# A change to a kernel

A Trainium2 kernel in Tile. Each change is traced through the code before it is run; then its result is given, and at the end why.

## The inputs

From the reference program:

~~~python
D_MODEL = 2048
BATCH = 1
SEQ = 1024
DEPTH = 1
MIX_WIDTH = D_MODEL
DA_HEADS = 8
DA_HEAD_DIM = 64
DA_WIDTH = DA_HEADS * 2 * DA_HEAD_DIM
GDN_HEADS = 8
GDN_HEAD_DIM = 128
GDN_WIDTH = GDN_HEADS * GDN_HEAD_DIM
CONV_K = 4
GDN_CHUNK = 64
Q_BLOCK = 128
REL_BUCKETS = 32
REL_MAX_DIST = 128
RMS_EPS = 1e-6
NEG_INF = -1e30
IN_COLS = 4 * DA_WIDTH + 4 * GDN_WIDTH + 2 * GDN_HEADS
kernel_name = "hymba_diffattn_gdn_hybrid"
_drawn_inputs = setup_inputs
def setup_inputs(seed: int = 0) -> dict:
    key = jax.random.key(seed)
    ks = jax.random.split(key, 16)
    f32 = jnp.float32
    x = jax.random.normal(ks[0], (BATCH, SEQ, D_MODEL), f32)
    norm_w = 1.0 + 0.02 * jax.random.normal(ks[1], (DEPTH, D_MODEL), f32)
    w_in = jax.random.normal(ks[2], (DEPTH, D_MODEL, IN_COLS), f32) * (D_MODEL ** -0.5)
    w_out = jax.random.normal(ks[3], (DEPTH, MIX_WIDTH, D_MODEL), f32) * (MIX_WIDTH ** -0.5)
    lambda_q1 = 0.1 * jax.random.normal(ks[4], (DEPTH, DA_HEAD_DIM), f32)
    lambda_k1 = 0.1 * jax.random.normal(ks[5], (DEPTH, DA_HEAD_DIM), f32)
    lambda_q2 = 0.1 * jax.random.normal(ks[6], (DEPTH, DA_HEAD_DIM), f32)
    lambda_k2 = 0.1 * jax.random.normal(ks[7], (DEPTH, DA_HEAD_DIM), f32)
    da_subln_w = 1.0 + 0.02 * jax.random.normal(ks[8], (DEPTH, 2 * DA_HEAD_DIM), f32)
    rel_bias = 0.5 * jax.random.normal(ks[9], (REL_BUCKETS, DA_HEADS), f32)
    conv_w = jax.random.normal(ks[10], (DEPTH, CONV_K, 3 * GDN_WIDTH), f32) * (CONV_K ** -0.5)
    a_log = jnp.log(jax.random.uniform(ks[11], (DEPTH, GDN_HEADS), f32, 1.0, 16.0))
    dt_bias = 0.1 * jax.random.normal(ks[12], (DEPTH, GDN_HEADS), f32)
    gdn_norm_w = 1.0 + 0.02 * jax.random.normal(ks[13], (DEPTH, GDN_HEAD_DIM), f32)
    final_norm_w = 1.0 + 0.02 * jax.random.normal(ks[14], (D_MODEL,), f32)
    return {"x": x, "norm_w": norm_w, "w_in": w_in, "w_out": w_out,
            "lambda_q1": lambda_q1, "lambda_k1": lambda_k1, "lambda_q2": lambda_q2, "lambda_k2": lambda_k2,
            "da_subln_w": da_subln_w, "rel_bias": rel_bias, "conv_w": conv_w, "a_log": a_log,
            "dt_bias": dt_bias, "gdn_norm_w": gdn_norm_w, "final_norm_w": final_norm_w}
def setup_inputs(seed=0):
    import zlib
    import numpy as np
    out = dict(_drawn_inputs(seed))
    spreads = {}
    factors = {'norm_w': 3.085,
     'lambda_k1': 5.876,
     'lambda_q2': 6.25,
     'da_subln_w': 8.0,
     'dt_bias': 8.0,
     'gdn_norm_w': 8.0,
     'final_norm_w': 2.785}
    for name, (base, spread) in spreads.items():
        noise = np.random.default_rng([zlib.crc32(name.encode()), seed]).standard_normal(out[name].shape)
        drawn = base * np.exp(spread * noise) if base else spread * noise
        out[name] = __import__('jax').numpy.asarray(drawn.astype(out[name].dtype))
    for name, factor in factors.items():
        out[name] = (out[name] * factor).astype(out[name].dtype)
    return out
~~~

## The kernel

This version passes the check below. Parts that the changes do not touch are left out, as marked.

~~~python
import math
from contextlib import ExitStack
import numpy as np
import concourse.bass as bass
import concourse.tile as tile
from concourse import mybir
from concourse.masks import make_identity
from concourse._compat import with_exitstack
F32 = mybir.dt.float32
F32R = mybir.dt.float32r
F16 = mybir.dt.float16
BF16 = mybir.dt.bfloat16
# ... lines 13 to 19 left out
D = 2048
H = 8
P = 128
NT = T // P
ND = D // P
NH = ND // 2
# ... lines 26 to 50 left out
blocked = set()
def parts_of(name, block):
    if name not in blocked:
        return [name]
    if isinstance(block, int):
        block = block,
    return [f"{name}@{i}" for i in (range(4) if block is None else block)]
class Op:
    def __init__(self, eng, name, fn, args, kw):
        block = kw.pop("block", None)
# ... lines 61 to 64 left out
        self.ins = [k for v in self.aps for k in parts_of(v.name, block)]
        self.psum = {v.name for v in self.aps if v.space == PSUM}
        self.outs = parts_of(self.out.name, block)
        if isinstance(kw.get("accum_out"), bass.AP):
            self.outs.append(kw["accum_out"].name)
    def cost(self):
# ... lines 71 to 81 left out
        if self.eng == "dve":
            if self.name == "tensor_reduce":
                n = free_len(kw["in_"])
            if self.name in ("tensor_copy", "tensor_scalar", "memset") and all(i.space != PSUM for i in self.aps):
# ... lines 86 to 98 left out
class Choice:
    def __init__(self, *ops, lean=0.0):
        self.ops, self.lean = ops, lean
# ... lines 102 to 111 left out
class Copy:
# ... lines 113 to 116 left out
class Lane:
    def __init__(self, name):
        self.name, self.tasks, self.head = name, [], None
    def push(self, task):
        self.tasks.append(task)
    def advance(self):
        moved = False
        while self.tasks:
            if self.head is not None:
# ... lines 126 to 134 left out
class Planner:
    def __init__(self, tc, lanes):
        self.tc, self.nc = tc, tc.nc
        self.free = dict(pe=0.0, act=0.0, dve=0.0, pool=0.0, queue=0.0, dma=0.0)
        self.wr, self.rd, self.base, self.after = {}, {}, {}, {}
        self.pending, self.nw, self.nr = [], {}, {}
        self.lanes = [Lane(n) for n in lanes]
        self.gone = 0.0
# ... lines 143 to 149 left out
    def touch(self, name):
        name = name.partition("@")[0]
        if name in self.after:
            prev, base = self.after[name]
            if prev is not None:
# ... lines 155 to 164 left out
            del self.after[name]
# ... lines 166 to 175 left out
    def ready(self, op):
        return max(self.free[op.eng], self.due(op))
    def due(self, op):
        t = 0.0
        if op.eng in SELF:
            name, lo, hi, end = self.recent.get(op.eng, ("", 0, 0, 0.0))
            for v in op.aps:
                if v.name == name:
                    a, b = span(v)
                    if a <= hi and lo <= b:
# ... lines 186 to 198 left out
    def pick(self, op):
# ... lines 200 to 202 left out
        for o in op.ops:
            t = self.ready(o)
            end = t + o.cost() + (op.lean if o is op.ops[0] else 0.0)
            if best is None or end < best[2]:
                best = o, t, end
        return best[:2]
    def do(self, op):
# ... lines 210 to 212 left out
        if LOG is not None:
            LOG.append((op.eng, op.name, t0, t1, op.line, t0 - self.free[op.eng], op.ins, op.outs))
        self.free[op.eng] = t1
# ... lines 216 to 222 left out
    def dma(self, out, in_):
        self.pending.append(Copy(out, in_))
        self.nw[out.name] = self.nw.get(out.name, 0) + 1
        self.nr[in_.name] = self.nr.get(in_.name, 0) + 1
    def dma_ready(self, d):
# ... lines 228 to 230 left out
        return max(self.free["queue"], self.ring[0], self.freed(o, "dma"), self.seen(self.wr.get(i, {}), "dma"),
                   self.seen(self.wr.get(o, {}), "dma"), self.seen(self.rd.get(o, {}), "dma"))
    def start(self, d):
# ... lines 234 to 240 left out
        self.free["queue"] = t0 + q
        size = free_len(d.out) * d.out.shape[0] * 4
        t1 = max(t0 + q + 0.65, self.free["dma"]) + max(size / 360e3, 0.05)
        if LOG is not None:
            LOG.append(("dma", o, t0, t1, 0, i, (), ()))
        self.free["dma"] = t1
# ... lines 247 to 251 left out
    def run(self, stop):
        while True:
            while any([lane.advance() for lane in self.lanes]):
# ... lines 255 to 258 left out
            for k, d in enumerate(self.pending):
# ... lines 260 to 267 left out
            busy = 0.0 if busy > self.free["pe"] + margin else self.free["pe"] + 0.2
            for lane in self.lanes:
                if isinstance(lane.head, (Op, Choice)):
# ... lines 271 to 275 left out
            if best is None:
                raise RuntimeError("every lane waits: " + str([(n.name, n.head) for n in self.lanes]))
            self.now = max(self.now, at)
            if isinstance(best, Copy):
# ... lines 280 to 283 left out
class Pool:
    def __init__(self, plan, stack, base=None, **kw):
# ... lines 286 to 288 left out
        self.base = plan.gone if base is None else base
        stack.callback(self.close)
    def tile(self, shape, dt, name, bufs=1):
        h = self.hist.setdefault(name, [])
        t = self.pool.tile(shape, dt, name=name, bufs=bufs)
        self.plan.after[t.name] = (h[-bufs] if len(h) >= bufs else None, {"": self.base})
        h.append(t.name)
        return t
    def close(self):
        plan = self.plan
        for h in self.hist.values():
            for k in h:
                while plan.nw.get(k) or plan.nr.get(k):
                    plan.start(next(d for d in plan.pending if k in (d.out.name, d.in_.name)))
                plan.gone = max(plan.gone, plan.last(k))
ORDER = (("A11", "B11"), ("S2", "T2"), ("S3", "T3"), ("S1", "T1"), ("A12", "B21"), ("A22", "T4"), ("S4", "B22"))
ENGINES = ("PE", "Activation", "DVE", "Pool", "SP")
@with_exitstack
def hybrid_trunk(ctx: ExitStack, tc: tile.TileContext, a, out):
    nc = tc.nc
    plan = Planner(tc, ("drain", "follow", "outputs", "weights", "tails", "keys", "lead", "products"))
    drain, follow, outputs, weights_, tails, keys, lead, main = plan.lanes
    pe, act, dve, pool = plan.engines
    dma = plan.dma
    cst = Pool(plan, ctx, name="cst", bufs=1)
    dram = Pool(plan, ctx, name="dram", bufs=1, space=DRAM)
    def scratch(name, shape):
        return dram.tile(shape, F32, name)
    def small(name, shape, dt=F32):
        return cst.tile(shape, dt, name)
    ident = small("ident", [P, P])
    make_identity(nc, ident)
    ones = small("ones", [P, P])
    mhalf = small("mhalf", [P, NT])
    for t, v in ((ones, 1.0), (mhalf, -0.5)):
        plan.do(pool.memset(t, v))
    gdn_w = small("gdn_w", [P, 1])
    sub_w = small("sub_w", [P, 1])
    w_in, w_out = a["w_in"][0], a["w_out"][0]
    x = a["x"][0]
    w_v = w_in.rearrange("(a p) c -> p a c", p=P)
    kd = [scratch(f"kd{h}", [P, T]) for h in range(H)]
    ed = [scratch(f"ed{h}", [P, NT, P]) for h in range(H)]
    u12d = [scratch(f"u12d{h}", [64, NT, 64]) for h in range(H)]
    khd = [scratch(f"khd{h}", [P, NT, P]) for h in range(H)]
    n12d = [scratch(f"n12d{h}", [64, NT, 64]) for h in range(H)]
    ad = scratch("ad", [H, NT, 2, 64, 64])
    ud = scratch("ud", [H, NT, 2, 64, 64])
    td = scratch("td", [H, NT, 2, 64, 64])
    grow = scratch("grow", [H * NT, P])
    mixed = [scratch(f"mixed{i}", [P, H, T]) for i in range(2)]
    qd = [scratch(f"qd{h}", [P, 3, T]) for h in range(H)]
    kdh = [scratch(f"kdh{h}", [P, T]) for h in range(H)]
    kdl = [scratch(f"kdl{h}", [P, T]) for h in range(H)]
    vdh = [scratch(f"vdh{h}", [P, NT, P]) for h in range(H)]
    vdl = [scratch(f"vdl{h}", [P, NT, P]) for h in range(H)]
    gd = [scratch(f"gd{h}", [P, T]) for h in range(H)]
    zd = [scratch(f"zd{h}", [P, T]) for h in range(H)]
    bvec = [scratch(f"bvec{h}", [P, VPITCH]) for h in range(H)]
    done = set()
    box = {}
    def when(*keys):
        return lambda: all(k in done for k in keys)
    def junk(n):
        return cst.tile([P, D // 2], BF16, "jkw")[:, :n]
    def silu2(y, th):
        yield act.activation(th, y, AF.Tanh, scale=0.5)
        yield dve.scalar_tensor_tensor(out=y, in0=th, scalar=1.0, in1=y, op0=ALU.add, op1=ALU.mult)
    def split(hi, lo, src, lean=None):
        yield act.activation(hi, src, AF.Copy)
        ops = [e.tensor_tensor(out=lo, in0=src, in1=f32(hi), op=ALU.subtract) for e in (dve, pool)]
        yield ops[0] if lean is None else Choice(*ops, lean=lean)
    right = ctx.enter_context(ExitStack())
    ph1 = ctx.enter_context(ExitStack())
    def rpool(stack, name):
        return Pool(plan, stack, name=name, bufs=1, side="right", reuse_waits="tile")
    hp = Pool(plan, ph1, name="hp", bufs=1)
    wp = Pool(plan, ph1, name="wp", bufs=1)
    hb = {n: (hp.tile([P, NH, 512], F16, f"{n}h"), hp.tile([P, NH, 512], F16, f"{n}l"))
          for n in ("B11", "T2", "T3", "T1", "B21", "T4", "B22")}
    blocked.clear()
    blocked.update(t.name for pair in hb.values() for t in pair)
    ps = Pool(plan, ctx, name="ps", bufs=1, space=PSUM)
    BANKS = 4
    def bank():
        return ps.tile([P, 512], F32, "bank", BANKS)
    def wide():
        return ps.tile([P, 512], F32, "prod", 2)
    side_free = [True]
    def side_bank():
        yield lambda: side_free[0]
        side_free[0] = False
        return ps.tile([P, 512], F32, "side")
    def side_done():
        side_free[0] = True
    def pow2_floor(dst, src):
        yield pool.tensor_tensor(out=dst, in0=src, in1=mhalf[:, :free_len(dst)], op=ALU.pow)
        yield dve.tensor_scalar(out=dst.bitcast(I32), in0=dst.bitcast(I32), scalar1=0x7F800000, scalar2=None,
                                op0=ALU.bitwise_and)
# ... lines 388 to 394 stand in the diff
        half_d = [slice(k * (D // 2), (k + 1) * (D // 2)) for k in range(2)]
        def load(m):
            if m >= 4:
# ... lines 398 to 411 stand in the diff
        yield dve.tensor_reduce(out=nmx[:, 0:1], in_=nw16, axis=AX.X, op=ALU.max)
        yield dve.tensor_reduce(out=nmx[:, 1:2], in_=nw16, axis=AX.X, op=ALU.min, negate=True)
        yield dve.tensor_tensor(out=nmx[:, 0:1], in0=nmx[:, 0:1], in1=nmx[:, 1:2], op=ALU.max)
        pt = wide()
        yield pe.transpose(out=pt[:1, :P], in_=nmx[:, 0:1], identity=ident)
        big = xs.tile([1, 1], F32, "big")
        yield dve.tensor_reduce(out=big, in_=pt[:1, :P], axis=AX.X, op=ALU.max)
        yield dve.tensor_scalar(out=big, in0=big, scalar1=1e-18, scalar2=2.0 ** -7, op0=ALU.max, op1=ALU.mult)
        yield dve.tensor_tensor(out=big, in0=big, in1=big, op=ALU.mult)
        yield pe.matmul(pt[:, :1], ones[:1], big, start=True, stop=True)
        hsq = xs.tile([P, 1], F32, "hsq")
        yield dve.tensor_copy(hsq, pt[:, :1])
        hsc = xs.tile([P, 1], F32, "hsc")
        yield from pow2_floor(hsc, hsq)
        yield dve.reciprocal(hun, hsc)
# ... lines 427 to 432 stand in the diff
                    yield act.activation(junk(D // 2), xt[tb][:, sl], AF.Square, accum_out=ss[:, k:k + 1])
                ms = xs.tile([P, 1], F32, "ms", 2)
                yield dve.tensor_tensor(out=ms, in0=ss[:, 0:1], in1=ss[:, 1:2], op=ALU.add)
                yield dve.tensor_scalar(out=ms, in0=ms, scalar1=1.0 / D, scalar2=EPS, op0=ALU.mult, op1=ALU.add)
                r = rs[tb] = xs.tile([P, 1], F32, "rs", 4)
                yield pool.tensor_tensor(out=r, in0=ms, in1=mhalf[:, 0:1], op=ALU.pow)
                yield pool.tensor_tensor(out=r, in0=r, in1=hsc, op=ALU.mult)
            for k, sl in enumerate(half_d):
                for tb in pair:
# ... lines 442 to 551 stand in the diff
        yield from pow2_floor(abs_, f2)
        yield act.activation(abst[:, :, :16], abw, AF.Copy, scale=abs_)
        yield dve.scalar_tensor_tensor(out=abst[:, :, 16:], in0=abw, scalar=abs_, in1=abst[:, :, :16],
# ... lines 555 to 561 stand in the diff
            yield when(("cols", i))
            cs = slice(i * P, (i + 1) * P)
            for m, (n, g, r) in enumerate(NARROW):
                bh, bl = hb[n]
                c0 = (r * 4 + i) * 32
                for k in range(NH):
                    yield pe.matmul(pt[:, c0:c0 + 32], bh[:, k, cs], abst[:, g * NH + k], start=m < 3 and k == 0,
                                    stop=False, block=i)
                    yield pe.matmul(pt[:, c0:c0 + 16], bl[:, k, cs], abst[:, g * NH + k, :16], start=False,
                                    stop=m != 2 and k == NH - 1, block=i)
        done.add("narrow")
# ... lines 573 to 582 stand in the diff
    issued, drained = [0], [0]
    W_LEAN = 0.5
    def weights():
        cur = None
        for j in range(len(jobs) + 1):
            nxt = {"j": j} if j < len(jobs) else None
            cols = jobs[j][0] if nxt is not None else None
            def load(n):
                c, g = {"A11": (0, 0), "A12": (0, 1), "A21": (1, 0), "A22": (1, 1)}[n]
                t = nxt[n] = wp.tile([P, NH, P], F32, "raw", 6)
                dma(t, w_v[:, g * NH:(g + 1) * NH, cols[c]:cols[c] + P])
            def square(n, k):
                return act.activation(junk(D // 2).rearrange("p (a c) -> p a c", a=NH), nxt[n], AF.Square,
                                      accum_out=nxt["ssq"][:, k:k + 1])
            def scaled(n, c):
                return act.activation(nxt[n], nxt[n], AF.Copy, scale=nxt["s"][:, c:c + 1])
            def wsplit(st, idx):
                g = 7 * st["j"] + idx
                yield lambda: issued[0] >= g - 2
                n = ORDER[idx][0]
                hi = wp.tile([P, NH, P], F16, "whi", 3)
                lo = wp.tile([P, NH, P], F16, "wlo", 3)
                yield act.activation(hi, st[n], AF.Copy)
                yield Choice(*(e.tensor_tensor(out=lo, in0=st[n], in1=hi, op=ALU.subtract) for e in (dve, pool)),
                             lean=1.0)
                ready_w[g] = hi, lo
            def either(**kw):
                ops = [e.tensor_tensor(**kw) for e in (dve, pool)]
                return Choice(*ops, lean=W_LEAN) if nxt["j"] == 0 else ops[1]
            if j == 0:
                yield when("loads")
            for i in range(7):
                if cur is not None and i < 5:
                    yield from wsplit(cur, i + 2)
                if nxt is None:
                    continue
                if i == 0:
                    nxt["ssq"] = wp.tile([P, 4], F32, "ssq", 2)
                    load("A11")
                elif i == 1:
                    load("A21")
                    yield square("A11", 0)
                elif i == 2:
                    nxt["S1"] = wp.tile([P, NH, P], F32, "raw", 6)
                    load("A12")
                    yield square("A21", 2)
                elif i == 3:
                    load("A22")
                    yield square("A12", 1)
                elif i == 4:
                    yield square("A22", 3)
                elif i == 5:
                    pt = yield from side_bank()
                    yield pe.matmul(pt[:, :4], ones, nxt["ssq"], start=True, stop=True)
                    f2 = wp.tile([P, 2], F32, "f2", 2)
                    yield dve.tensor_reduce(out=f2, in_=pt[:, :4].rearrange("p (b k) -> p b k", b=2), axis=AX.X,
                                            op=ALU.add)
                    side_done()
                    yield dve.tensor_scalar(out=f2, in0=f2, scalar1=2.0 ** -28, scalar2=1e-37, op0=ALU.mult,
                                            op1=ALU.max)
                    s = wp.tile([P, 2], F32, "sc", 2)
                    yield from pow2_floor(s, f2)
                    un = wp.tile([P, 4], F32, "un", 2)
                    yield dve.reciprocal(un[:, 0:2], s)
                    yield dve.scalar_tensor_tensor(out=un[:, 2:3], in0=s[:, 0:1], scalar=jobs[j][3], in1=un[:, 1:2],
                                                   op0=ALU.mult, op1=ALU.mult)
                    yield dve.tensor_tensor(out=un[:, 3:4], in0=un[:, 0:1], in1=hun, op=ALU.mult)
                    nxt["s"], nxt["u"], nxt["back"] = s, un[:, 3:4], un[:, 2:3]
                    state[j] = nxt
                    yield scaled("A11", 0)
                    yield scaled("A21", 1)
                    yield from wsplit(nxt, 0)
                    yield scaled("A22", 1)
                    yield either(out=nxt["S1"], in0=nxt["A21"], in1=nxt["A22"], op=ALU.add)
                    s2 = nxt["S2"] = wp.tile([P, NH, P], F32, "raw", 6)
                    yield either(out=s2, in0=nxt["S1"], in1=nxt["A11"], op=ALU.subtract)
                    nxt["S3"] = nxt["A21"]
                    yield either(out=nxt["S3"], in0=nxt["A11"], in1=nxt["A21"], op=ALU.subtract)
                    yield scaled("A12", 0)
                else:
                    yield from wsplit(nxt, 1)
                    nxt["S4"] = nxt["S2"]
                    yield either(out=nxt["S4"], in0=nxt["A12"], in1=nxt["S2"], op=ALU.subtract)
# ... lines 666 to 668 left out
    def ev_tile(name):
        flags = users.get(name, [])
        yield lambda: all(flags)
        users[name] = []
        return box["kp" if name == "U1" else "ev"].tile([P, 512 + HALO], F32, name)
    def consume(name, task):
# ... lines 675 to 680 left out
        outputs.push(run())
    def early():
        tiles = [wide(), wide()]
        for i in range(4):
            yield when(("cols", i))
            cs = slice(i * P, (i + 1) * P)
            for g, pt in enumerate(tiles):
                yield lambda: g in ready_w
                w, b = ready_w[g], hb[ORDER[g][1]]
                for k in range(NH):
                    yield pe.matmul(pt[:, cs], w[0][:, k], b[0][:, k, cs], start=k == 0, stop=False, block=i)
                    yield pe.matmul(pt[:, cs], w[0][:, k], b[1][:, k, cs], start=False, stop=False, block=i)
                    yield pe.matmul(pt[:, cs], w[1][:, k], b[0][:, k, cs], start=False, stop=k == NH - 1, block=i)
                if i == 3:
                    issued[0] += 1
                    drain.push(collect(0, g, pt))
    def products():
        yield from early()
        for j in range(len(jobs)):
            for idx in range(7):
# ... lines 701 to 704 left out
                w, b = ready_w.pop(g), hb[ORDER[idx][1]]
# ... lines 706 to 711 left out
                drain.push(collect(j, idx, pt))
    acc_ = {}
    def collect(j, idx, pt):
# ... lines 715 to 719 left out
        def add(dst, other):
            return dve.scalar_tensor_tensor(out=dst[:, HALO:], in0=pt, scalar=u, in1=other[:, HALO:], op0=ALU.mult,
                                            op1=ALU.add)
        def rescale(t):
            return act.activation(t[:, HALO:], t[:, HALO:], AF.Copy, scale=back)
        def halo(dst, src):
            yield pool.memset(src[:, :HALO], 0.0)
            yield pool.tensor_copy(dst[:, 1:HALO], src[:, 512 + 1:])
        if idx == 0:
            q = acc_["q"] = yield from ev_tile("q")
            yield act.activation(q[:, HALO:], pt, AF.Copy, scale=u)
# ... lines 731 to 761 left out
        elif idx == 5:
# ... lines 763 to 786 left out
    def aux(dt=F32):
        return box["ev"].tile([P, 512], dt, "c0")
    def decay():
        with ExitStack() as st:
# ... lines 791 to 803 left out
            pt = bank()
            yield pe.transpose(out=pt[:, :96], in_=cw, identity=ident[:96, :96])
            yield dve.tensor_copy(cwT, pt[:, :96])
            yield when("narrow")
# ... lines 808 to 830 left out
            pt = bank()
# ... lines 832 to 834 left out
            pt = bank()
# ... lines 836 to 838 left out
            pt = bank()
            yield pe.transpose(out=pt[:64, :P], in_=Gf, identity=ident)
# ... lines 841 to 846 left out
            yield dve.tensor_tensor(out=wj, in0=gl, in1=Gc, op=ALU.subtract)
# ... lines 848 to 850 left out
        tails.push(tables())
    def conv_silu(X, ct, y):
        def w(j):
            return cwT[:, j * 24 + ct:j * 24 + ct + 1]
        yield act.activation(y, X[:, HALO:], AF.Copy, scale=w(3))
# ... lines 856 to 860 left out
    def key_conv(h, hf, X):
        yield lambda: "kp" in box and (h in ytile or h < 3 or ("key", h - 3) in done)
# ... lines 863 to 867 left out
        if len(halves) == 2:
            keys.push(key_head(h, y))
            if h == H - 2:
                keys.push(inverse())
    def key_head(h, y):
# ... lines 873 to 886 left out
        for g in range(2):
            pt = bank()
            for k in range(4):
                c = 4 * g + k
                yield pe.transpose(out=pt[:, k * P:(k + 1) * P], in_=y[:, c * P:(c + 1) * P], identity=ident)
# ... lines 892 to 895 left out
        yield dve.tensor_scalar(out=sk, in0=sk, scalar1=4.0 * EPS, scalar2=None, op0=ALU.add)
        yield pool.tensor_tensor(out=rk[:, h], in0=sk, in1=mhalf[:, :NT], op=ALU.pow)
        for c in range(NT):
            yield dve.scalar_tensor_tensor(out=e[:, c], in0=e[:, c], scalar=Gc[:, h, c:c + 1], in1=low,
                                           op0=ALU.subtract, op1=ALU.add)
        pts = []
        for g in range(2):
            pt = bank()
# ... lines 904 to 906 left out
            pts.append(pt)
        yield act.activation(e, e, AF.Exp)
        dma(ed[h], e)
        yield dve.tensor_tensor(out=wj[:, h], in0=wj[:, h], in1=rk[:, h], op=ALU.mult)
        yield dve.tensor_tensor(out=brk[:, h], in0=beta[:, h], in1=rk[:, h], op=ALU.mult)
        yield dve.scalar_tensor_tensor(out=nd, in0=brk[:, h], scalar=-1.0, in1=rk[:, h], op0=ALU.mult, op1=ALU.mult)
        for c in range(NT):
            yield dve.scalar_tensor_tensor(out=n[:, c], in0=pts[c // 4][:, c % 4 * P:(c % 4 + 1) * P],
                                           scalar=nd[:, c:c + 1], in1=e[:, c], op0=ALU.mult, op1=ALU.mult)
        yield dve.scalar_tensor_tensor(out=rki[:, h], in0=sk, scalar=0.5, in1=rk[:, h], op0=ALU.mult, op1=ALU.mult)
        yield pool.tensor_tensor(out=kt, in0=kt, in1=wj[:, h].unsqueeze(2).to_broadcast([P, NT, P]), op=ALU.mult)
        dma(khd[h], kt)
        done.add(("key", h))
# ... lines 920 to 922 left out
    def inverse():
        yield when("tables")
# ... lines 925 to 932 left out
        keys.push(operands("a"))
# ... lines 934 to 953 left out
    def merge(mg):
        def load(h):
            n12 = mg.tile([64, NT, 64], F32, "n12", 2)
            dma(n12, n12d[h])
            t11 = mg.tile([64, NT, 64], F32, "t11", 2)
            dma(t11, td[h, :, 0].rearrange("c j i -> j c i"))
            u22 = mg.tile([64, NT, 64], F32, "u22", 3)
            dma(u22, ud[h, :, 1].rearrange("c j i -> j c i"))
            return n12, t11, u22
        def step(lhs, rhs):
            pt = bank()
# ... lines 965 to 967 left out
        def keep(pt):
            yt = mg.tile([64, NT, 64], F32, "yt", 3)
            yield act.activation(yt, pt[:64].rearrange("p (c i) -> p c i", c=NT), AF.Copy)
            return yt
        nxt = {0: load(0), 1: load(1)}
        pt = yield from step(*nxt[0][:2])
        for h in range(H):
            yt = yield from keep(pt)
            if h + 2 < H:
                nxt[h + 2] = load(h + 2)
# ... lines 978 to 982 left out
    def tables():
        with ExitStack() as st:
# ... lines 985 to 992 left out
            for i, nme in enumerate(("lambda_q1", "lambda_k1", "lambda_q2", "lambda_k2")):
# ... lines 994 to 1001 left out
            yield dve.tensor_tensor(out=nlam, in0=lam[:, 1:2], in1=lam[:, 0:1], op=ALU.subtract)
            yield dve.tensor_scalar(out=nlam, in0=nlam, scalar1=LAMBDA_INIT, scalar2=None, op0=ALU.subtract)
            yield dve.tensor_scalar(out=sub_s, in0=sub_w, scalar1=0.5 * (1.0 - LAMBDA_INIT) * P ** 0.5, scalar2=None, op0=ALU.mult)
            for h in range(H):
                pb = bank()
# ... lines 1007 to 1010 left out
        done.add("tables")
    def hsl(hf):
        return slice(hf * 512, hf * 512 + 512)
    def gate_half(d, hf, X):
# ... lines 1015 to 1017 left out
        done.add((d.name, hf))
    def qk_half(h, key, hf, X):
        y = X[:, HALO:]
        hi = aux(F32R)
        yield from split(hi, y.bitcast(F32R), y, 1.0)
        if key:
            places = (kdh[h], f32(hi)), (kdl[h], y)
        else:
            places = (qd[h][:, 0], f32(hi)), (qd[h][:, 1], y), (qd[h][:, 2], f32(hi))
        for d, t in places:
            dma(d[:, hsl(hf)], t)
        if not key and hf:
            done.add(("qk", h))
    def v_half(h, hf, X):
        v = X[:, HALO:]
        pt = yield from side_bank()
        for k in range(4):
            yield pe.transpose(out=pt[:, k * P:(k + 1) * P], in_=v[:, k * P:(k + 1) * P], identity=ident)
        hi = aux(F32R)
        yield from split(hi, v.bitcast(F32R), pt)
        side_done()
        for d, t in ((vdh, f32(hi)), (vdl, v)):
            dma(d[h][:, 4 * hf:4 * hf + 4], t.rearrange("p (k v) -> p k v", k=4))
    LEAD = 4
    probs, freed = [0], set()
    def attention():
        tp = box["tp"]
        first = issued[0]
        plan.margin = lambda: 1.2 if (at[0] - LEAD) * (start_gdn - first) > len(units) * (issued[0] - first) else 0.3
# ... lines 1047 to 1049 left out
        tiles, sums, prob = {}, {}, {}
# ... lines 1051 to 1054 left out
        def kload(h, m):
            if h >= H or ("qk", h) not in done or (h, m) in kst:
# ... lines 1057 to 1061 left out
        def qload(i):
            if i >= len(units) or i in qst or ("qk", units[i][0]) not in done:
# ... lines 1064 to 1071 left out
        def scores(i):
# ... lines 1073 to 1081 left out
            for lo_, hi_ in spans(qb):
                s = bank()
# ... lines 1084 to 1090 left out
        def fill():
            while at[0] < len(units):
                u = units[at[0]]
                n = len(spans(u[1]))
                if live[0] + n > BANKS or ("qk", u[0]) not in done:
# ... lines 1096 to 1100 left out
        def peaks(u):
            h, qb, m = u
            n = (qb + 1) * P
            nm = mins[u] = tp.tile([P, 2], F32, "nm", 2)
            if h not in bias:
                bload(h)
            for k, (s, lo_, hi_) in enumerate(tiles[u]):
# ... lines 1108 to 1113 left out
                yield dve.tensor_reduce(out=nm[:, k:k + 1], in_=s[:, :w], axis=AX.X, op=ALU.max, negate=True)
            if len(tiles[u]) > 1:
                yield dve.tensor_tensor(out=nm[:, 0:1], in0=nm[:, 0:1], in1=nm[:, 1:2], op=ALU.min)
            if qb == NT - 1 and m and h + 1 < H:
                bload(h + 1)
        def powers(u):
# ... lines 1120 to 1127 left out
            if m == 0:
                sums[h, qb] = tp.tile([P, 2, 2], F32, "sum", 2)
            l = sums[h, qb][:, m]
            for k, (s, lo_, hi_) in enumerate(tiles[u]):
# ... lines 1132 to 1136 left out
        def mixture(u):
            h, qb, m = u
            l = sums[h, qb]
# ... lines 1140 to 1148 left out
            for k, (s, lo_, hi_) in enumerate(tiles[u]):
# ... lines 1150 to 1153 left out
            if qb % 2:
                follow.push(attend(h, qb // 2, (prob[h, qb - 1], prob[h, qb]), l1[h]))
        for i, u in enumerate(units):
            if at[0] <= i:
                yield when(("qk", u[0]))
# ... lines 1159 to 1174 left out
    def attend(h, pr, pm, l1):
# ... lines 1176 to 1179 left out
        def turn(g):
            pt = yield from side_bank()
            lay = [(2 * g, 0, 256), (2 * g + 1, 0, 256)] if g < pr else [(2 * g, 0, 256), (2 * g + 1, 128, 128)]
            off, spots = 0, []
            for kb, q0, w in lay:
                spots.append((kb, q0, w, off))
                for qq in range(q0 // P, 2):
                    yield pe.transpose(out=pt[:, off:off + P], in_=pm[qq][kb // 4][0][:, kb % 4 * P:(kb % 4 + 1) * P],
                                       identity=ident)
                    off += P
            if g % 2 or g == pr:
                freed.update(p[g // 2][1] for p in pm)
            ah = tp.tile([P, 512], F32R, "ah", 2)
            al = tp.tile([P, 512], F32R, "al", 2)
            yield from split(ah[:, :off], al[:, :off], pt[:, :off])
            side_done()
            return ah, al, spots
        nxt = yield from turn(0)
        n = 4 * h + pr
        yield lambda: n == 0 or ("attend", (n - 1) // 4, (n - 1) % 4) in done
        po = ps.tile([P, 512], F32, "av")
        for g in range(pr + 1):
            (ah, al, spots), nxt = nxt, (yield from turn(g + 1)) if g < pr else None
            for kb, q0, w, o0 in spots:
                first, last = kb == 0, kb == 2 * pr + 1
                dst = po[:, q0:q0 + w]
                yield pe.matmul(dst, vh[:, kb], ah[:, o0:o0 + w], start=first, stop=False)
                yield pe.matmul(dst, vl[:, kb], ah[:, o0:o0 + w], start=False, stop=False)
                yield pe.matmul(dst, vh[:, kb], al[:, o0:o0 + w], start=False, stop=last)
        tails.push(conclude(h, pr, po, l1))
        if pr == 3 and h + 1 < H:
            load_values(h + 1)
    def conclude(h, pr, po, l1):
# ... lines 1213 to 1217 left out
        yield act.activation(oT, po[:, :256], AF.Copy)
        ss = tp.tile([P, 2], F32, "ss", 2)
        for qq in range(2):
            yield pe.transpose(out=po[:, 256 + qq * P:256 + (qq + 1) * P], in_=oT[:, qq * P:(qq + 1) * P],
                               identity=ident)
        for qq in range(2):
            yield act.activation(junk(P), po[:, 256 + qq * P:256 + (qq + 1) * P], AF.Square, accum_out=ss[:, qq:qq + 1])
        yield dve.scalar_tensor_tensor(out=ss, in0=l1[:, 2 * pr:2 * pr + 2], scalar=P * EPS, in1=ss, op0=ALU.mult,
                                       op1=ALU.add)
        yield pool.tensor_tensor(out=ss, in0=ss, in1=mhalf[:, :2], op=ALU.pow)
        for qq in range(2):
            yield act.activation(oT[:, qq * P:(qq + 1) * P], po[:, 256 + qq * P:256 + (qq + 1) * P], AF.Copy,
                                 scale=ss[:, qq:qq + 1])
        for qq in range(2):
            yield pe.transpose(out=po[:, qq * P:(qq + 1) * P], in_=oT[:, qq * P:(qq + 1) * P], identity=ident)
        yield dve.scalar_tensor_tensor(out=gt, in0=po[:, :256], scalar=sub_s, in1=gt, op0=ALU.mult, op1=ALU.mult)
        dma(mixed[0][:, h, tp2], gt)
        done.add(("attend", h, pr))
    heads = {}
    def head_state(h):
        if "gp" not in box:
            yield when(("attend", H - 1, 3))
# ... lines 1240 to 1243 left out
        if h not in heads:
            if h >= 2:
                yield when(("scan", h - 2))
            gp = box["gp"]
            heads[h] = dict(qT=gp.tile([P, T], F32, "qT", 2), vr=gp.tile([P, NT, P], F32, "vr", 2),
                            rq=gp.tile([P, NT], F32, "rq", 2), parts=0)
        return heads[h]
    def gdn_part(st, h):
        st["parts"] += 1
        if st["parts"] == 4:
            follow.push(scan(h))
    def query_half(h, hf, X):
# ... lines 1256 to 1258 left out
        pt = yield from side_bank()
        for k in range(4):
            yield pe.transpose(out=pt[:, k * P:(k + 1) * P], in_=qh[:, k * P:(k + 1) * P], identity=ident)
# ... lines 1262 to 1266 left out
    def value_half(h, hf, X):
# ... lines 1268 to 1270 left out
        pt = yield from side_bank()
        for k in range(4):
            yield pe.transpose(out=pt[:, k * P:(k + 1) * P], in_=y[:, k * P:(k + 1) * P], identity=ident)
        for k in range(4):
            c = 4 * hf + k
            yield act.activation(st["vr"][:, c], pt[:, k * P:(k + 1) * P], AF.Copy, scale=rki[:, h, c:c + 1])
# ... lines 1277 to 1294 left out
    def scan(h):
# ... lines 1296 to 1300 left out
        yield dve.tensor_scalar(out=rq, in0=rq, scalar1=4.0 * EPS, scalar2=None, op0=ALU.add)
        yield pool.tensor_tensor(out=rq, in0=rq, in1=mhalf[:, :NT], op=ALU.pow)
        yield dve.tensor_scalar(out=rq, in0=rq, scalar1=P ** -0.5, scalar2=None, op0=ALU.mult)
        def scores(g):
            kT, qk = ahead[h, g][:2]
            pt = bank()
# ... lines 1307 to 1318 left out
        for c in range(NT):
            kT, qk, U, kh = ahead[h, c // 4]
            k = c % 4
            tb, tk = slice(c * P, (c + 1) * P), slice(k * P, (k + 1) * P)
            R = vr[:, c]
            if c:
                pt = bank()
# ... lines 1326 to 1329 left out
                p1 = bank()
                yield pe.matmul(p1[:, :P], qT[:, tb], S, start=True, stop=True)
            p2 = bank()
            yield pe.matmul(p2[:, :P], U[:, k], R, start=True, stop=True)
            vn = gp.tile([P, P], F32, "vn", 2)
            yield act.activation(vn, p2[:, :P], AF.Copy, scale=brk[:, h, c:c + 1])
            if c:
                yield act.activation(o[:, c], p1[:, :P], AF.Copy, scale=eg[:, h, c:c + 1])
            p4 = bank()
# ... lines 1339 to 1347 left out
            p3 = bank()
# ... lines 1349 to 1358 left out
        tails.push(scan_end(h, so))
    def scan_end(h, so):
# ... lines 1361 to 1363 left out
        for g in range(2):
            yield when((zd[h].name, g))
            dma(zts[g], zd[h][:, hsl(g)])
        sc = gp.tile([P, NT], F32, "sc", 2)
        yield dve.tensor_tensor(out=sc, in0=rq, in1=rq, op=ALU.mult)
        yield dve.scalar_tensor_tensor(out=sc, in0=sc, scalar=1.0 / P, in1=so, op0=ALU.mult, op1=ALU.mult)
        yield dve.tensor_scalar(out=sc, in0=sc, scalar1=EPS, scalar2=None, op0=ALU.add)
        yield pool.tensor_tensor(out=sc, in0=sc, in1=mhalf[:, :NT], op=ALU.pow)
        yield dve.scalar_tensor_tensor(out=sc, in0=sc, scalar=0.5, in1=rq, op0=ALU.mult, op1=ALU.mult)
        for g in range(2):
# ... lines 1374 to 1376 left out
            pt = bank()
            for k in range(4):
                yield pe.transpose(out=pt[:, k * P:(k + 1) * P], in_=o[:, 4 * g + k], identity=ident)
# ... lines 1380 to 1382 left out
        done.add(("scan", h))
    LATE_Z, Z_AFTER = 2, {7: 6}
    def job(c0, c1, conv, sink, second=1.0):
        jobs.append(((c0, c1), conv, sink, second))
# ... lines 1387 to 1406 left out
    outputs.push(startup())
    weights_.push(weights())
    main.push(products())
    add, sub = ALU.add, ALU.subtract
# ... lines 1411 to 1435 left out
    def prepare(r, side, blocks, names):
        hi, lo = (hp.tile([P, 4, 512], F32R, n) for n in names)
        blocked.update((hi.name, lo.name))
        w = 1 if len(blocks) > 1 else 2
        for c in range(0, 4, w):
            ks = slice(c, c + w)
            kw = dict(block=tuple(range(c, c + w)))
            src = raw[r, side, blocks[0]][:, ks]
            if w == 1:
                x2 = raw[r, side, blocks[1]][:, c]
                t = spare[side][c % len(spare[side])]
                yield Choice(*(e.tensor_tensor(out=t, in0=src[:, 0], in1=x2, op=blocks[2]) for e in (dve, pool)),
                             lean=SUM_LEAN)
                src = t.unsqueeze(1)
            yield act.activation(hi[:, ks], src, AF.Copy, **kw)
            yield Choice(*(e.tensor_tensor(out=lo[:, ks], in0=src, in1=f32(hi[:, ks]), op=sub, **kw)
                           for e in (dve, pool)), lean=LO_LEAN)
        return hi, lo
    SUM_LEAN, LO_LEAN = 0.0, 1.0
    def acc_load(pool_, tag, bufs, pr, tb, parts):
        w = 1024 // len(parts)
        for part in parts:
            t = pool_.tile([P, w], F32, tag, bufs)
            c0 = pr * 1024 + part * w
            dma(t, x[tb * P:(tb + 1) * P, c0:c0 + w])
            for j in range(w // 512):
                acc[tb, 2 * pr + part + j] = t[:, j * 512:(j + 1) * 512]
            whole.setdefault(tb, []).append((t, c0))
    whole = {}
    def gdn_done():
        return all(("scan", h) in done for h in range(H)) and drained[0] == LAST and not outputs.tasks
    def second_half():
# ... lines 1468 to 1470 left out
        for tb in (4, 5, 6, 7, 0, 1, 2, 3):
            acc_load(fp, "acc", 8, 1, tb, (0,))
        for side in "ab":
            spare[side].append(fp.tile([P, 512], F32, f"spare_{side}"))
    def operands(side):
        left = side == "a"
        lead_in = ("21", "11", "22", "12") if left else ("12", "11", "22", "21")
        for n, name in enumerate(lead_in[:3]):
            yield lambda: issued[0] >= LAST - (6, 5, 4)[n if n == 2 else 0 if left else 1]
            block_load(0, side, name)
            if n == 1 and not left:
                for tb in (4, 5, 6, 7, 0, 1):
                    acc_load(wp, "raw", 6, 0, tb, (0,))
# ... lines 1484 to 1510 left out
    def out_products():
        for g in range(7 * len(ROUNDS)):
            r, m = divmod(g, 7)
            pr = ROUNDS[r][1]
            for tl in range(4):
# ... lines 1516 to 1521 left out
                for q, (lt, rt) in enumerate(((ah, bh), (al, bh), (ah, bl))):
                    for k in range(4):
                        yield pe.matmul(pt, lt[:, k, t0], rt[:, k], start=q + k == 0, stop=q == 2 and k == 3, block=k)
                drain.push(collect_out(pt, tl, pr, PRODS[m][2]))
# ... lines 1526 to 1530 left out
            if r == 3 and m in (4, 6):
                for tl in range(4):
                    outputs.push(last_norm(tl + (4 if m == 4 else 0)))
# ... lines 1534 to 1540 left out
    def last_norm(tb):
        yield lambda: count[2] >= ends[tb] and "fnw" in box
        fp = box["fp"]
        tiles = whole[tb]
        ss = fp.tile([P, 4], F32, "fss", 2)
        for k, (t, c0) in enumerate(tiles):
            yield act.activation(junk(free_len(t)), t, AF.Square, accum_out=ss[:, k:k + 1])
        ms = fp.tile([P, 1], F32, "fms", 2)
        yield dve.tensor_reduce(out=ms, in_=ss[:, :len(tiles)], axis=AX.X, op=ALU.add)
        yield dve.tensor_scalar(out=ms, in0=ms, scalar1=1.0 / D, scalar2=EPS, op0=ALU.mult, op1=ALU.add)
        rs = fp.tile([P, 1], F32, "frs", 2)
        yield pool.tensor_tensor(out=rs, in0=ms, in1=mhalf[:, 0:1], op=ALU.pow)
        for t, c0 in tiles:
            n = free_len(t)
            yield dve.scalar_tensor_tensor(out=t, in0=t, scalar=rs, in1=box["fnw"][:, c0:c0 + n], op0=ALU.mult,
                                           op1=ALU.mult)
            dma(out[tb * P:(tb + 1) * P, c0:c0 + n], t)
    weights_.push(operands("b"))
    main.push(out_products())
    plan.run(lambda: not any(n.tasks for n in plan.lanes))
    while plan.pending:
        plan.start(plan.pending[0])
    if LOG is not None:
# ... lines 1564 to 1595 left out
~~~

## The check

Each version is built for the chip and then run in the instruction-level simulator with its race detector on. The run must end, and the outputs must be finite and agree with the reference within bounds. A version can fail by a data race, a semaphore race, a deadlock, NaN or inf, wrong values, a read of memory that it has not written, or a refusal by the build. The simulator fills memory that was never written with NaN and refuses most reads of bytes that still belong to an earlier tile. Tile gives a tile its slot at its first write; tiles of one tag take their slots in the order in which the code first writes them, while other ready work may be reordered; a deadlock over slots is found when the kernel is built. The race detector takes semaphore waits and drains, with what follows from them, as order. Queue order serves between TensorE's matmuls and transposes, except in the row-tile case below; on another engine it does not order a compute instruction's write after an earlier compute instruction's read, whatever the distance. It also counts as data races, when nothing orders them, two engines on one PSUM bank and 32-partition quadrant, reads included; two matmuls from different row tiles of one tiling mode into one bank and quadrant; and two Pool instructions in which different Q7 cores both read or both write the same 16 partitions, the cores being counted from each operand's start partition. A wait on an engine's compute instruction covers its earlier compute instructions. Most reads of SBUF or PSUM bytes last written under another tensor's name are refused, padding included.

## Change 1, to the kernel above

~~~diff
--- before.py
+++ after.py
@@ -388,7 +388,7 @@
     hun = small("hun", [P, 1])
     SEQ = (4, 0, 5, 1, 6, 2, 7, 3)
     xt = {}
-    def normalise(xs):
+    def normalise(xs, abw):
         nwb = xs.tile([P, D], F32, "nwb")
         nw16 = xs.tile([P, ND], F32, "nw16")
         dma(nw16, a["norm_w"][0].rearrange("(p a) -> p a", p=P))
@@ -398,14 +398,19 @@
                 yield when(("turned", m - 4))
             t = xt[SEQ[m]] = xs.tile([P, D], F32, "xt", 4)
             dma(t, x[SEQ[m] * P:(SEQ[m] + 1) * P, :])
+            done.add(("loaded", m))
+        def rest():
+            for m in range(4, 8):
+                yield from load(m)
         for m in range(2):
             yield from load(m)
         for sl in half_d:
             dma(nwb[:, sl], bcast_rows(a["norm_w"][0, sl]))
-        done.add("narrow_in")
+        dma(abw, w_v[:, :, 8192:8208])
         for m in range(2, 4):
             yield from load(m)
         done.add("loads")
+        follow.push(rest())
         dma(gdn_w, a["gdn_norm_w"].rearrange("o p -> p o"))
         dma(sub_w, a["da_subln_w"].rearrange("o p -> p o"))
         nmx = xs.tile([P, 2], F32, "nmx")
@@ -427,6 +432,7 @@
         for i in range(4):
             pair = SEQ[2 * i:2 * i + 2]
             rs = {}
+            yield when(("loaded", 2 * i + 1))
             for tb in pair:
                 ss = xs.tile([P, 2], F32, "ss", 2)
                 for k, sl in enumerate(half_d):
@@ -442,110 +448,92 @@
                     yield dve.scalar_tensor_tensor(out=xt[tb][:, sl], in0=xt[tb][:, sl], scalar=rs[tb], in1=nwb[:, sl],
                                                    op0=ALU.mult, op1=ALU.mult)
                     done.add(("normed", tb, k))
-            if i < 2:
-                for m in range(2 * i + 4, 2 * i + 6):
-                    yield from load(m)
     def combine(xs):
         turns = [(n, nm) for n in range(8) for nm in ("B12", "B11", "B22", "B21")]
-        turned, gone = [0], [0]
-        pts = {}
-        def turn(wait):
-            while turned[0] < len(turns) and turned[0] < gone[0] + 5:
-                n, nm = turns[turned[0]]
+        turned, gone = [0], set()
+        pts, b12, sb = {}, {}, {}
+        def turn():
+            for m, (n, nm) in enumerate(turns):
                 i, q = n // 2, n % 2
+                far = nm in ("B22", "B21")
                 tb = i + 4 * (nm in ("B12", "B22"))
-                d0 = 4 * q + (8 if nm in ("B22", "B21") else 0)
-                key = "normed", tb, int(nm in ("B22", "B21"))
-                if key not in done:
-                    if not wait:
-                        return
-                    yield when(key)
-                if turned[0] % 5 < 4:
-                    pt = bank()
-                elif wait or side_free[0]:
-                    pt = yield from side_bank()
-                else:
-                    return
-                pts[nm, n] = pt
+                yield lambda: all(k in gone for k in range(m - 4))
+                yield when(("normed", tb, int(far)))
+                pt = pts[nm, n] = bank() if m % 5 < 4 else (yield from side_bank())
                 for k in range(4):
-                    c0 = (d0 + k) * P
+                    c0 = (4 * q + 8 * far + k) * P
                     yield pe.transpose(out=pt[:, k * P:(k + 1) * P], in_=xt[tb][:, c0:c0 + P], identity=ident)
-                turned[0] += 1
-                if q and nm in ("B22", "B21"):
+                if q and far:
                     done.add(("turned", 2 * i + (nm == "B21")))
-                if wait:
-                    return
-        def need(m, n):
-            while (m, n) not in pts:
-                yield from turn(True)
-        def free():
-            if gone[0] % 5 == 4:
+        def free(nm, n):
+            m = turns.index((n, nm))
+            if m % 5 == 4:
                 side_done()
-            gone[0] += 1
-            yield from turn(False)
-        b12 = {}
+            gone.add(m)
+        def need(nm, n):
+            return lambda: (nm, n) in pts
         def first(n):
-            yield from need("B12", n)
+            yield need("B12", n)
             b12[n] = xs.tile([P, 512], F32, "b12", 2)
             yield act.activation(b12[n], pts["B12", n], AF.Copy)
-            yield from free()
-        def parts(n):
+            free("B12", n)
+        def make(n, m, l, r):
+            if n:
+                yield when(("split", m, n - 1))
+            elif m == "T4":
+                yield when("abst")
+            t = sb[m, n] = xs.tile([P, 512], F32, m)
+            yield dve.tensor_tensor(out=t, in0=l, in1=r, op=ALU.subtract)
+            done.add((m, n))
+        def sums():
+            yield from first(0)
+            for n in range(8):
+                yield need("B11", n)
+                yield from make(n, "T1", b12[n], pts["B11", n])
+                yield need("B22", n)
+                yield from make(n, "T3", pts["B22", n], b12[n])
+                yield from make(n, "T2", pts["B22", n], sb["T1", n])
+                yield need("B21", n)
+                yield from make(n, "T4", pts["B21", n], sb["T2", n])
+                if n + 1 < 8:
+                    yield from first(n + 1)
+        def parts(m, n):
             i, q = n // 2, n % 2
-            sb = {m: xs.tile([P, 512], F32, m) for m in ("T1", "T2", "T3", "T4")}
-            dst = {m: [t[:, 4 * q:4 * q + 4, i * P:(i + 1) * P] for t in hb[m]] for m in hb}
-            def src(m):
-                return (sb[m] if m in sb else pts[m, n]).rearrange("p (k t) -> p k t", k=4)
-            def hi(m):
-                ops = [e.activation(dst[m][0], src(m), AF.Copy, block=i) if e is act else
-                       e.tensor_copy(dst[m][0], src(m), block=i) for e in (dve, act)]
-                return Choice(*ops, lean=0.4) if m in sb else ops[1]
-            def lo(m):
-                ops = [e.tensor_tensor(out=dst[m][1], in0=src(m), in1=dst[m][0], op=ALU.subtract, block=i)
-                       for e in (dve, pool)]
-                return Choice(*ops, lean=1.5) if m in sb else ops[0]
-            yield from need("B11", n)
-            yield dve.tensor_tensor(out=sb["T1"], in0=b12[n], in1=pts["B11", n], op=ALU.subtract)
-            yield from need("B22", n)
-            yield dve.tensor_tensor(out=sb["T3"], in0=pts["B22", n], in1=b12[n], op=ALU.subtract)
-            yield dve.tensor_tensor(out=sb["T2"], in0=pts["B22", n], in1=sb["T1"], op=ALU.subtract)
-            yield hi("B11")
-            yield hi("T1")
-            yield lo("T1")
-            yield lo("B11")
-            yield from free()
-            yield hi("B22")
-            yield hi("T3")
-            yield lo("T3")
-            yield from need("B21", n)
-            yield when("abst")
-            yield dve.tensor_tensor(out=sb["T4"], in0=pts["B21", n], in1=sb["T2"], op=ALU.subtract)
-            yield lo("B22")
-            yield from free()
-            yield hi("B21")
-            yield hi("T2")
-            yield lo("T2")
-            yield lo("B21")
-            yield from free()
-            if n + 1 < 8:
-                yield from first(n + 1)
-            yield hi("T4")
-            yield lo("T4")
-            if q:
-                done.add(("cols", i))
-        yield from first(0)
-        for n in range(8):
-            yield from parts(n)
+            hi, lo = (t[:, 4 * q:4 * q + 4, i * P:(i + 1) * P] for t in hb[m])
+            src = (sb if m in SUMS else pts)[m, n].rearrange("p (k t) -> p k t", k=4)
+            ops = dve.tensor_copy(hi, src, block=i), act.activation(hi, src, AF.Copy, block=i)
+            yield Choice(*ops, lean=0.4) if m in SUMS else ops[1]
+            ops = [e.tensor_tensor(out=lo, in0=src, in1=hi, op=ALU.subtract, block=i) for e in (dve, pool)]
+            yield Choice(*ops, lean=1.5) if m in SUMS else ops[0]
+            done.add(("split", m, n))
+        SUMS = "T1", "T3", "T2", "T4"
+        def split_sums():
+            for n in range(8):
+                for m in SUMS:
+                    yield when((m, n))
+                    yield from parts(m, n)
+        def split_blocks():
+            for n in range(8):
+                for m, after in (("B11", "T1"), ("B22", "T2"), ("B21", "T4")):
+                    yield when((after, n))
+                    yield from parts(m, n)
+                    free(m, n)
+                yield when(("split", "T4", n))
+                if n % 2:
+                    done.add(("cols", n // 2))
+        keys.push(turn())
+        drain.push(split_blocks())
+        tails.push(split_sums())
+        yield from sums()
     NARROW = (("B11", 0, 0), ("B21", 1, 1), ("T1", 0, 2), ("B22", 1, 2))
     abu = small("abu", [P, 1])
-    def narrow(xs):
-        abw = xs.tile([P, 512], F32, "T4")[:, :256].rearrange("p (a c) -> p a c", a=ND)
+    def narrow(xs, abw):
+        yield when("loads")
         abst = xs.tile([P, ND, 32], F16, "abst")
         abq = xs.tile([P, 1], F32, "abq")
         f2 = xs.tile([P, 1], F32, "abf")
         abs_ = xs.tile([P, 1], F32, "abs")
         pt = box["ab"] = ps.tile([P, 512], F32, "av")
-        yield when("narrow_in")
-        dma(abw, w_v[:, :, 8192:8208])
         yield act.activation(junk(256).rearrange("p (a c) -> p a c", a=ND), abw, AF.Square, accum_out=abq)
         yield pe.matmul(pt[:, :1], ones, abq, start=True, stop=True)
         yield dve.tensor_scalar(out=f2, in0=pt[:, :1], scalar1=2.0 ** -28, scalar2=1e-37, op0=ALU.mult, op1=ALU.max)
@@ -555,7 +543,7 @@
                                        op0=ALU.mult, op1=ALU.subtract)
         done.add("abst")
         yield dve.reciprocal(abu, abs_)
-        keys.push(narrow_sums(abst))
+        follow.push(narrow_sums(abst))
     def narrow_sums(abst):
         pt = box["ab"]
         for i in range(4):
@@ -573,10 +561,11 @@
     def startup():
         with ExitStack() as st:
             xs = rpool(st, "xs")
-            follow.push(normalise(xs))
-            drain.push(narrow(xs))
+            abw = xs.tile([P, 512], F32, "T4")[:, :256].rearrange("p (a c) -> p a c", a=ND)
+            lead.push(normalise(xs, abw))
+            follow.push(narrow(xs, abw))
             yield from combine(xs)
-            yield when("narrow")
+            yield when("narrow", ("cols", 3))
         box["ev"] = rpool(right, "ev")
         lead.push(decay())
     ready_w, state = {}, {}
~~~

### Trace

1. The hunks, in the diff's order.
   - `normalise(xs, abw)`: takes `abw`, marks `("loaded", m)`, issues `dma(abw, w_v[:, :, 8192:8208])` itself, and moves loads 4 to 7 into `rest()` on lane `follow`.
   - Pair loop: adds `yield when(("loaded", 2 * i + 1))` and drops the in-loop loads.
   - `combine`: one generator becomes four: `turn` on `keys`, `split_blocks` on `drain`, `split_sums` on `tails`, `sums` on `outputs`. It touches PSUM tags `bank` (4) and `side` (1), the SBUF tags `b12` and `T1` to `T4`, and the `hb` halves.
   - `narrow`: receives `abw`, waits on `loads`, and pushes `narrow_sums` on `follow`.
   - `startup`: allocates `abw` under tag `T4`, puts `normalise` on `lead` and `narrow` on `follow`, and waits for `narrow` and `("cols", 3)`.

2. Loads. Does the `xt` ring (4 slots) stay ordered? m = 0 to 3 load at once and m = 4 waits for `("turned", 0)`. `turn` sets that after the four transposes of B22 at n = 1 (i = 0, q = 1), for token block 4 = `SEQ[0]`, whose last reader that is. B21 at n = 1 sets `("turned", 1)` for block 0 = `SEQ[1]`. For m = 7, `("turned", 3)` comes from B21 at n = 3, block 1 = `SEQ[3]`. Each mark follows the last read of the tile it releases.

3. Lane `follow`. Could `rest` sit behind something that needs it? `narrow` is pushed first by `startup`; `normalise` then pushes `rest`; `narrow` pushes `narrow_sums` only as it ends. The order is narrow, rest, narrow_sums. `narrow` waits for `loads` only, set before any normalising, so `rest` is reached, and `narrow_sums`, which needs every `cols`, comes last. For i = 2, `("loaded", 5)` comes from `rest` while `lead` waits, with no cycle.

4. `abw` and `T4`. `abw` is written by the DMA in `normalise` before `done.add("loads")`, and its reads in `narrow` are issued after that. `make(0, "T4", ...)` waits for `abst`, set after the last read of `abw`. The order abw, then T4, is closed by `elif m == "T4": yield when("abst")`.

5. Banks. Turn m waits until every k ≤ m − 5 is in `gone`. m = 0 to 3 take `bank` tiles, m = 4 takes `side`, and m = 5 reuses the bank of m = 0, which is gone. m = 31 waits until m = 26 is gone. m = 9 needs `side`, released when `first(1)` calls `free("B12", 1)` for m = 4. `weights` takes `side` under the same flag and returns it after its reduce. Reuse of banks is sound.

6. Who frees a bank while `sums` may still read it? B11 is freed after `when(("T1", n))` and its own split; B22 after `T2`, the last of T3 and T2; B21 after `T4`. All readers are already issued.

7. The single-slot tags. `T1` at n = 1 waits for `("split", "T1", 0)`; its other reader, the T2 subtraction at n = 0, is earlier in the same lane. `T2` is read by T4 in that lane and by its split. `split_sums` and `sums` use the same order T1, T3, T2, T4. First trip: turn 0, b12, T1, T3, T2, then T4 after `abst`, then turn 4. Last trip: n = 7 has no `first(8)`, and `("cols", 3)` is set. No cycle appears.

8. Visibility of `pts`. Removed: `need` ran `yield from turn(True)` in the consumer's own lane, so all four transposes were issued before the consumer continued. Now `need` returns `lambda: (nm, n) in pts`, tested on lane `outputs`. On lane `keys`, `pts[nm, n] = pt = bank() if m % 5 < 4 else (yield from side_bank())` stands before the loop of four `pe.transpose` yields. Can the consumer's read be issued first?

9. Trip m = 0. After `("normed", 4, 0)`, `keys` enters `("B12", 0)` and stops with transpose 0 as head. `while any([lane.advance() for lane in self.lanes])` repeats until nothing moves, so `outputs` sees the key and puts `act.activation(b12[n], pts["B12", n], AF.Copy)` at its head in the same round. Both ops now compete.

10. Their ready times. Transpose 0 needs the DVE product over 1024 columns just issued, about a microsecond away. The activation reads a tile with no recorded write. The body of `due` is mostly left out; the printed `dma_ready` uses `self.seen(self.wr.get(i, {}), "dma")`, where a name without writes gives an empty record, so it adds no delay. ACT has ended this pair's Square ops, since the `rs` used by that DVE product depends on them; weight squares still wait for their loads. The activation then looks ready earlier and is emitted ahead of the transposes.

11. Is there another guard? `nw` counts only pending DMA writes. The other cross-lane hand-overs printed publish after the issue: `ready_w[g] = hi, lo` follows both split ops, `done.add((m, n))` follows the subtraction, and collects are pushed after the matmuls. That style fits a planner without a check for unwritten tiles. A check in the unseen lines of `due` would save this version; none is printed.

12. Consequence. Tile takes dependences from program order, so a read traced before the tile's first write gets no wait on it. For m = 0 the `bank` tile has not been written, and it has no slot before its first write. Later trips repeat the pattern for B11, B22 and B21 whenever `sums` is waiting at `need`, where the bank would hold another tile's data.

13. Remaining places. The new operands are legal: ACT and DVE read PSUM, while Pool is offered only for SBUF sources because PSUM blocks take `ops[0]`, the DVE form. SBUF growth is nil.

14. Weighing. Slots, banks and lanes close. The open fault is the key published before its transposes, met at the very first turn. The forecast is a read of a PSUM tile that has not been written, with some chance that an unseen planner check prevents it.

Verdict before the run: it reads memory that it has not written, or goes out of bounds (chance of passing: 33 in 100).

### Result

The version read memory that it had not written, or went out of bounds.

~~~text
RuntimeError: Attempt to read data for psum tensor bank_294 (id: 5) accessed memory that's uninitialized
~~~

## Trying a fix

Steps 8 to 12 found this fault: `bank_294` in the message is likely the PSUM tile that `turn` publishes in `pts` before its transposes are issued. The repair must publish the key after the fourth one, which mends every consumer through `need`, the side tiles included.

~~~diff
--- before.py
+++ after.py
@@ -460,8 +460,9 @@
                 yield lambda: all(k in gone for k in range(m - 4))
                 yield when(("normed", tb, int(far)))
-                pt = pts[nm, n] = bank() if m % 5 < 4 else (yield from side_bank())
+                pt = bank() if m % 5 < 4 else (yield from side_bank())
                 for k in range(4):
                     c0 = (4 * q + 8 * far + k) * P
                     yield pe.transpose(out=pt[:, k * P:(k + 1) * P], in_=xt[tb][:, c0:c0 + P], identity=ident)
+                pts[nm, n] = pt
                 if q and far:
                     done.add(("turned", 2 * i + (nm == "B21")))
~~~

`need` now holds until all four transposes of a turn are issued, so every read follows its writes in program order. No tile is added. Turn m still waits only for turns up to m − 5, and no consumer needs a later turn to free an earlier one, so no cycle arises. What remains is a second fault hidden by this early stop, such as a left-out wait that relied on the old lane order. Chance of passing: 85 in 100.

The patched version passed the check.

The pass confirms that moving the store ends the read of an unwritten tile. It does not show which turn failed, and the patched version was not run on a chip. The patch cures the fault: the dictionary entry now appears only after all four writes are issued. Each reader takes the whole tile, so none could rightly be issued sooner, and the split into four lanes stays. Moving the store is not the only repair, so "must" in the try is too strong: a separate mark, set after the fourth transpose and waited on in `need`, would also serve.

## Why change 1 failed

Tile takes dependences from program order, so an operation that reads a tile must be issued after the operations that write what it reads. A tile may be published to another lane earlier only if something else holds the reader back until then; here nothing did. In the kernel before the change the early store also stood, but `yield from turn(True)` ran inside the single consuming generator, which could not go on before all four transposes were issued.

The fault would also be there on a chip (not run): nothing orders the read after the transposes, and the Trainium skill's PSUM page says PSUM data persists from earlier work, so stale values could be copied.

The trace in hindsight. The forecast was right. Step 8 decided it, by locating the store ahead of the transposes; step 12 drew the missing dependence.

Step 7 is false in "then T4 after `abst`, then turn 4": turn 4 waits on `range(m - 4)`, which is `range(0)`, so on no freed bank. After turn 3 in its lane it needs only its `normed` key and the side bank, and may precede T4.

Steps 9 and 10 rested on left-out lines of `run` and `due`, and "weight squares still wait for their loads" was a guess about timing. Step 10's reason about the Square ops covers block 4 alone, because of the two blocks' sums `rs[4]` depends only on that block's. Step 12's "another tile's data" does not hold for turns 1 to 3, which take `bank` slots that no earlier turn used; reuse among the turns starts at m = 5. Step 11 is false in that the other hand-overs printed "publish after the issue", and step 4 takes a queued copy for a write: `dma` only appends to `pending` and raises the counts `nw` and `nr`, so `loads` and `("loaded", m)` are set before their copies are started. The lines that hold the readers of those copies back are left out. The failing run settles step 11's doubt: no planner check stopped the read. Neither run shows that m = 0 was the turn that failed. The patched version passed with the lanes, slots and bank waits of steps 2 to 7 left as they were.

To carry over. When one generator is split into producer and consumer lanes, check that what a consumer waits on, be it a key, a dictionary entry or another mark, is set after the last yielded write of the data that it reads, since a lane may be interrupted at every yield.
